# A change to a kernel

A Trainium2 kernel in Tile. Each change is traced through the code before it is run; then its result is given, and at the end why.

## The inputs

From the reference program:

~~~python
D_MODEL = 2048
BATCH = 1
SEQ = 256
DEPTH = 1
D_CONV = D_MODEL // 2
CONV_WIDTH = 3
N_HEADS = 16
N_KV_HEADS = 4
HEAD_DIM = 64
D_ATTN = N_HEADS * HEAD_DIM
D_KV = N_KV_HEADS * HEAD_DIM
WINDOW = 128
BLOCK = 128
ROPE_THETA = 10000.0
N_BRANCH = 2
D_FF = 5632
EPS = 1e-6
SPLIT_SIZES = (D_CONV, D_CONV, D_CONV, D_ATTN, D_KV, D_KV, D_MODEL, D_MODEL)
SPLIT_POINTS = tuple(int(p) for p in np.cumsum(SPLIT_SIZES)[:-1])
D_IN_PROJ = int(sum(SPLIT_SIZES))
kernel_name = "hybrid_gated_shortconv_swa_convffn"
_drawn_inputs = setup_inputs
def setup_inputs(seed: int = 0) -> dict:
    key = jax.random.key(seed)
    ks = jax.random.split(key, 16)
    f32 = jnp.float32
    def nrm(k, shape, fan_in):
        return jax.random.normal(k, shape, f32) * (fan_in ** -0.5)
    x = jax.random.normal(ks[0], (BATCH, SEQ, D_MODEL), f32)
    return {
        "x": x,
        "norm_mix_g": 1.0 + 0.02 * jax.random.normal(ks[1], (DEPTH, D_MODEL), f32),
        "w_in": nrm(ks[2], (DEPTH, D_MODEL, D_IN_PROJ), D_MODEL),
        "b_gate": 0.02 * jax.random.normal(ks[3], (DEPTH, N_BRANCH * D_MODEL), f32),
        "conv_a_w": nrm(ks[4], (DEPTH, CONV_WIDTH, D_CONV), CONV_WIDTH),
        "w_out_a": nrm(ks[5], (DEPTH, D_CONV, D_MODEL), D_CONV),
        "sink_logits": 0.5 * jax.random.normal(ks[6], (DEPTH, N_HEADS), f32),
        "w_o_attn": nrm(ks[7], (DEPTH, D_ATTN, D_MODEL), D_ATTN),
        "w_mix_out": nrm(ks[8], (DEPTH, D_MODEL, D_MODEL), D_MODEL),
        "norm_ffn_g": 1.0 + 0.02 * jax.random.normal(ks[9], (DEPTH, D_MODEL), f32),
        "ffn_w_up": nrm(ks[10], (DEPTH, D_MODEL, 2 * D_FF), D_MODEL),
        "ffn_conv_w": nrm(ks[11], (DEPTH, CONV_WIDTH, 2 * D_FF), CONV_WIDTH),
        "ffn_conv_b": 0.02 * jax.random.normal(ks[12], (DEPTH, 2 * D_FF), f32),
        "ffn_w_down": nrm(ks[13], (DEPTH, D_FF, D_MODEL), D_FF),
        "norm_final_g": 1.0 + 0.02 * jax.random.normal(ks[14], (D_MODEL,), f32),
    }
def setup_inputs(seed=0):
    import zlib
    import numpy as np
    out = dict(_drawn_inputs(seed))
    spreads = {}
    factors = {'norm_mix_g': 2.88,
     'b_gate': 8.0,
     'sink_logits': 64.0,
     'norm_ffn_g': 12.908,
     'ffn_conv_b': 13.439,
     'norm_final_g': 7.759}
    for name, (base, spread) in spreads.items():
        noise = np.random.default_rng([zlib.crc32(name.encode()), seed]).standard_normal(out[name].shape)
        drawn = base * np.exp(spread * noise) if base else spread * noise
        out[name] = __import__('jax').numpy.asarray(drawn.astype(out[name].dtype))
    for name, factor in factors.items():
        out[name] = (out[name] * factor).astype(out[name].dtype)
    return out
~~~

## The kernel

This version passes the check below. Lines that stand in the diff are not repeated here, as marked.

~~~python
from contextlib import ExitStack
import concourse.bass as bass
import concourse.tile as tile
from concourse import mybir
from concourse._compat import with_exitstack
F32 = mybir.dt.float32
F32R = mybir.dt.float32r
AF = mybir.ActivationFunctionType
ALU = mybir.AluOpType
AX = mybir.AxisListType
PSUM = bass.MemoryType.PSUM
P = 128
D = 2048
T = 256
KT = D // P
D_CONV = 1024
HEADS = 16
HD = 64
D_FF = 5632
FT = D_FF // P
EPS = 1e-6
WINDOW = 128
THETA = 10000.0
CH = 8
V_GMIX = 0
V_GFFN = V_GMIX + KT
V_GFIN = V_GFFN + KT
V_BGATE = V_GFIN + KT
V_CONVA = V_BGATE + 2 * KT
V_FCW = V_CONVA + 3 * 8
V_FCB = V_FCW + 3 * 2 * FT
V_SINK = V_FCB + 2 * FT
V_END = V_SINK + HEADS
# ... lines 34 to 45 stand in the diff
    lin = ctx.enter_context(tc.tile_pool(name="lin", bufs=4, space=PSUM))
    aps = ctx.enter_context(tc.tile_pool(name="aps", bufs=1, space=PSUM))
    x = cpool.tile([P, KT, T], F32, tag="x", name="x")
# ... lines 49 to 370 stand in the diff
    inv = np.float32(THETA) ** (-np.arange(half, dtype=np.float32) / np.float32(half))
    ang = (np.arange(T, dtype=np.float32)[:, None] * inv[None, :]).astype(np.float32).astype(np.float64)
    p = np.arange(P)
    c = np.zeros((P, C_END), np.float32)
# ... lines 375 to 383 stand in the diff
    import numpy as np
    def tiles(w):
        k, n = w.shape
        return np.ascontiguousarray(w.reshape(k // P, P, n // P, P).transpose(2, 1, 0, 3))
    def cols(v):
        return v.reshape(-1, P).T
    w = a["w_in"][0]
    cv, dc = 3 * D_CONV, D_CONV
    q0, k0, v0, g0 = cv, cv + 1024, cv + 1280, cv + 1536
    heads = [h for pair in PAIRS for h in pair]
    order = list(range(k0, k0 + 256)) + list(range(v0, v0 + 256))
    for h in heads:
        order += range(q0 + HD * h, q0 + HD * (h + 1))
    for j in range(8):
        for base in (dc, 2 * dc, 0):
            order += range(base + P * j, base + P * (j + 1))
    order += range(g0, g0 + 2 * D)
    up = []
    for i in range(FT):
        up += list(range(P * i, P * (i + 1))) + list(range(D_FF + P * i, D_FF + P * (i + 1)))
    att = [HD * h + d for h in heads for d in range(HD)]
    f32 = np.float32
    vec = np.concatenate(
        [
            cols(a["norm_mix_g"][0]),
            cols(a["norm_ffn_g"][0]),
            cols(a["norm_final_g"]),
            cols(a["b_gate"][0]),
            cols(a["conv_a_w"][0]),
            cols(a["ffn_conv_w"][0]),
            cols(a["ffn_conv_b"][0]),
            np.broadcast_to(a["sink_logits"][0], (P, HEADS)),
        ],
        axis=1,
    )
    return {
        "xT": np.ascontiguousarray(a["x"][0].T.reshape(KT, P, T).transpose(1, 0, 2)),
        "w_in": tiles(w[:, order]),
        "w_oa": tiles(a["w_out_a"][0]),
        "w_o": tiles(a["w_o_attn"][0][att, :]),
        "w_mix": tiles(a["w_mix_out"][0]),
        "w_up": tiles(a["ffn_w_up"][0][:, up]),
        "w_dn": tiles(a["ffn_w_down"][0]),
        "vec": np.ascontiguousarray(vec),
        "cst": _constants(),
    }
def kernel(**inputs):
    import numpy as _np
    import concourse.bacc as _bacc
    import concourse.tile as _tile
    from concourse.bass_utils import run_bass_kernel_spmd as _run
    nc = _bacc.Bacc("TRN2", target_bir_lowering=False, num_devices=1)
    arrays, args = {}, []
    for name, a in _layout({k: _np.asarray(v) for k, v in inputs.items()}).items():
        arrays[f"in_{name}_dram"] = a
        args.append(nc.dram_tensor(f"in_{name}_dram", a.shape, F32, kind="ExternalInput").ap())
    args.append(nc.dram_tensor("out_0_dram", (P, KT, T), F32, kind="ExternalOutput").ap())
    with _tile.TileContext(nc) as tc:
        hybrid_block_kernel(tc, *args)
    r = _run(nc, [arrays], core_ids=[0])
    o = r.results[0]["out_0_dram"]
    return _np.ascontiguousarray(o.transpose(2, 1, 0)).reshape(1, T, D)
~~~

## The check

Each version is built for the chip and then run in the instruction-level simulator with its race detector on. The run must end, and the outputs must be finite and agree with the reference within bounds. A version can fail by a data race, a semaphore race, a deadlock, NaN or inf, wrong values, a read of memory that it has not written, or a refusal by the build. The simulator fills memory that was never written with NaN and refuses most reads of bytes that still belong to an earlier tile. Tile gives a tile its slot at its first write; tiles of one tag take their slots in the order in which the code first writes them, while other ready work may be reordered; a deadlock over slots is found when the kernel is built. The race detector takes semaphore waits and drains, with what follows from them, as order. Queue order serves between TensorE's matmuls and transposes, except in the row-tile case below; on another engine it does not order a compute instruction's write after an earlier compute instruction's read, whatever the distance. It also counts as data races, when nothing orders them, two engines on one PSUM bank and 32-partition quadrant, reads included; two matmuls from different row tiles of one tiling mode into one bank and quadrant; and two Pool instructions in which different Q7 cores both read or both write the same 16 partitions, the cores being counted from each operand's start partition. A wait on an engine's compute instruction covers its earlier compute instructions. Most reads of SBUF or PSUM bytes last written under another tensor's name are refused, padding included.

## Change 1, to the kernel above

~~~diff
--- before.py
+++ after.py
@@ -34,12 +34,13 @@
 C_COS = 0
 C_SIN = C_COS + T
 C_MASK = C_SIN + T
-C_ID = C_MASK + 2 * T
+C_ID = C_MASK + T
 C_END = C_ID + P
 PAIRS = [(t, 4 + t) for t in range(4)] + [(8 + t, 12 + t) for t in range(4)]
 @with_exitstack
 def hybrid_block_kernel(ctx: ExitStack, tc: tile.TileContext, xT, w_in, w_oa, w_o, w_mix, w_up, w_dn, vec, cst, out):
     nc = tc.nc
+    ctx.enter_context(tc.manual_schedule())
     cpool = ctx.enter_context(tc.tile_pool(name="cpool", bufs=1))
     wpool = ctx.enter_context(tc.tile_pool(name="wpool", bufs=4))
     spool = ctx.enter_context(tc.tile_pool(name="spool", bufs=2))
@@ -49,322 +50,421 @@
     vt = cpool.tile([P, V_END], F32, tag="vt", name="vt")
     ct = cpool.tile([P, C_END], F32, tag="ct", name="ct")
     ones = cpool.tile([P, P], F32, tag="ones", name="ones")
-    nc.vector.memset(ones, 1.0 / D)
+    eps = cpool.tile([P, 1], F32, tag="eps", name="eps")
+    nsink = cpool.tile([P, HEADS], F32, tag="nsink", name="nsink")
     ident = ct[:, C_ID : C_ID + P]
-    nc.sync.dma_start(vt, vec)
     def col(i):
         return vt[:, i : i + 1]
-    def load(src, n):
-        raw = wpool.tile([P, CH, P], F32, tag="raw", name="raw")
-        nc.sync.dma_start(raw[:, :n, :], src)
-        hi = wpool.tile([P, CH, P], F32R, tag="whi", name="whi")
-        lo = wpool.tile([P, CH, P], F32R, tag="wlo", name="wlo")
-        nc.scalar.copy(hi[:, :n, :], raw[:, :n, :])
-        nc.vector.tensor_tensor(lo[:, :n, :], raw[:, :n, :], hi[:, :n, :], op=ALU.subtract)
-        return hi, lo
+    due, active = [], []
+    now, count = [0], [0]
+    def at(n, fn):
+        due.append((n, count[0], fn))
+        count[0] += 1
+    def later(n, fn):
+        at(now[0] + n, fn)
+    def begin(fn, *args):
+        g = fn(*args)
+        if hasattr(g, "send") and next(g, 0) != 0:
+            active.append(g)
+    def step():
+        for g in list(active):
+            if next(g, 0) == 0:
+                active.remove(g)
+    def finish():
+        while active:
+            step()
+    def run_due():
+        step()
+        while True:
+            ready = sorted(d for d in due if d[0] <= now[0])
+            if not ready:
+                return
+            due.remove(ready[0])
+            begin(ready[0][2])
+    FETCH, HI, LO = 5, 3, 2
+    def run(groups):
+        chunks = []
+        for size, jobs, pre in groups:
+            n = jobs[0][1]
+            for k0 in range(0, n, size):
+                for i, job in enumerate(jobs):
+                    chunks.append((job, k0, min(size, n - k0), pre if i == 0 else None))
+        raws, his, los, banks = {}, {}, {}, {}
+        def fetch(c):
+            (w, *_), k0, kn, pre = chunks[c]
+            if pre is not None:
+                pre(0, k0, kn)
+            raws[c] = wpool.tile([P, CH, P], F32, tag="raw", name="raw")
+            nc.sync.dma_start(raws[c][:, :kn, :], w[:, k0 : k0 + kn, :])
+        def high(c):
+            _, k0, kn, pre = chunks[c]
+            if pre is not None:
+                pre(1, k0, kn)
+            his[c] = wpool.tile([P, CH, P], F32R, tag="whi", name="whi")
+            nc.scalar.copy(his[c][:, :kn, :], raws[c][:, :kn, :])
+        def low(c):
+            _, k0, kn, pre = chunks[c]
+            if pre is not None:
+                pre(2, k0, kn)
+            los[c] = wpool.tile([P, CH, P], F32R, tag="wlo", name="wlo")
+            nc.vector.tensor_tensor(los[c][:, :kn, :], raws.pop(c)[:, :kn, :], his[c][:, :kn, :], op=ALU.subtract)
+        nxt = 0
+        for c, (job, k0, kn, _) in enumerate(chunks):
+            while nxt <= c + FETCH:
+                for fn, i in ((fetch, nxt), (high, nxt - FETCH + HI), (low, nxt - FETCH + LO)):
+                    if 0 <= i < len(chunks):
+                        fn(i)
+                nxt += 1
+            _, n, rhs, epi = job
+            if k0 == 0:
+                banks[id(job)] = lin.tile([P, 2 * T], F32, tag="ps", name="ps")
+            ps = banks[id(job)]
+            hi, lo = his.pop(c), los.pop(c)
+            for k in range(k0, k0 + kn):
+                a, i, last = rhs(k), k - k0, k == n - 1
+                if not last:
+                    nc.tensor.matmul(ps, hi[:, i, :], a, start=k == 0, stop=False)
+                nc.tensor.matmul(ps[:, 0:T], lo[:, i, :], a[:, 0:T], start=False, stop=False)
+                if last:
+                    nc.tensor.matmul(ps, hi[:, i, :], a, start=False, stop=True)
+            now[0] += 1
+            run_due()
+            if k0 + kn == n:
+                begin(epi, banks.pop(id(job)))
+        finish()
     def split(dst, src):
         nc.scalar.copy(dst[:, 0:T], src)
+        yield 1
         nc.vector.tensor_tensor(dst[:, T : 2 * T], src, dst[:, 0:T], op=ALU.subtract)
-    jobs = []
-    LOOK = 3
-    state = {"chunks": [], "next": 0}
-    def run(jobs):
-        chunks = []
-        for j, (src, n, rhs, epi) in enumerate(jobs):
-            for k0 in range(0, n, CH):
-                chunks.append((j, k0, min(CH, n - k0)))
-        loaded = {}
-        nxt = 0
-        ps = None
-        for c, (j, k0, kn) in enumerate(chunks):
-            while nxt < len(chunks) and nxt <= c + LOOK:
-                jj, kk, nn = chunks[nxt]
-                loaded[nxt] = load(jobs[jj][0][:, kk : kk + nn, :], nn)
-                nxt += 1
-            src, n, rhs, epi = jobs[j]
-            if k0 == 0:
-                ps = lin.tile([P, 2 * T], F32, tag="ps", name="ps")
-            hi, lo = loaded.pop(c)
-            for k in range(k0, k0 + kn):
-                a = rhs(k)
-                i = k - k0
-                if k < n - 1:
-                    nc.tensor.matmul(ps, hi[:, i, :], a, start=k == 0, stop=False)
-                    nc.tensor.matmul(ps[:, 0:T], lo[:, i, :], a[:, 0:T], start=False, stop=False)
-                else:
-                    nc.tensor.matmul(ps[:, 0:T], lo[:, i, :], a[:, 0:T], start=False, stop=False)
-                    nc.tensor.matmul(ps, hi[:, i, :], a, start=False, stop=True)
-            if k0 + kn == n:
-                epi(ps)
-    def total(ps, name="tot"):
+    def gsplit_hi(dst, src, g):
+        nc.scalar.mul(dst[:, 0:T], src, g)
+    def gsplit_lo(dst, src, g):
+        nc.vector.scalar_tensor_tensor(dst[:, T : 2 * T], src, g, dst[:, 0:T], op0=ALU.mult, op1=ALU.subtract)
+    def total(ps, dst=None):
         b = spool.tile([P, T], F32, tag="evb", name="evb")
         nc.scalar.copy(b, ps[:, T : 2 * T])
-        t = spool.tile([P, T], F32, tag="evt", name=name)
-        nc.vector.tensor_tensor(t, ps[:, 0:T], b, op=ALU.add)
-        return t
-    def inv_rms(acc, name):
+        yield 1
+        if dst is None:
+            dst = spool.tile([P, T], F32, tag="evt", name="evt")
+        nc.vector.tensor_tensor(dst, ps[:, 0:T], b, op=ALU.add)
+        return dst
+    def inv_rms(parts, name):
         ps = aps.tile([P, 2 * T], F32, tag="tp", name="nps")
-        nc.tensor.matmul(ps[:, 0:T], ones, acc, start=True, stop=True)
-        v = spool.tile([P, T], F32, tag="evb", name="nv")
+        for i, a in enumerate(parts):
+            nc.tensor.matmul(ps[:, 0:T], ones, a, start=i == 0, stop=i == len(parts) - 1)
+        ln = spool.tile([P, T], F32, tag="evb", name="ln")
+        nc.scalar.activation(ln, ps[:, 0:T], AF.Ln, bias=eps)
+        v = spool.tile([P, T], F32, tag="evt", name="nv")
         nc.vector.tensor_scalar(v, ps[:, 0:T], EPS, None, op0=ALU.add)
-        s = spool.tile([P, T], F32, tag="evt", name="ns")
-        nc.scalar.activation(s, v, AF.Sqrt)
-        r0 = spool.tile([P, T], F32, tag="sq", name="nr")
-        nc.vector.reciprocal(r0, s)
-        t = spool.tile([P, T], F32, tag="evt", name="nt")
+        r0 = spool.tile([P, T], F32, tag="sq", name="r0")
+        nc.scalar.activation(r0, ln, AF.Exp, scale=-0.5)
+        t = spool.tile([P, T], F32, tag="evs", name="nt")
         nc.vector.tensor_tensor(t, r0, r0, op=ALU.mult)
-        nc.vector.tensor_tensor(t, t, v, op=ALU.mult)
-        nc.vector.tensor_scalar(t, t, -0.5, 1.5, op0=ALU.mult, op1=ALU.add)
+        nc.vector.scalar_tensor_tensor(t, t, -0.5, v, op0=ALU.mult, op1=ALU.mult)
         r = cpool.tile([P, T], F32, tag="r", name=name)
-        nc.vector.tensor_tensor(r, r0, t, op=ALU.mult)
+        nc.vector.scalar_tensor_tensor(r, t, 1.5, r0, op0=ALU.add, op1=ALU.mult)
         return r
     def conv3(dst, src, w0, w1, w2, bias):
         if bias is None:
-            nc.vector.tensor_scalar(dst, src, w1, None, op0=ALU.mult)
+            nc.scalar.mul(dst, src, w1)
         else:
             nc.scalar.activation(dst, src, AF.Identity, bias=bias, scale=w1)
+        yield 1
         nc.vector.scalar_tensor_tensor(dst[:, 1:T], src[:, 0 : T - 1], w0, dst[:, 1:T], op0=ALU.mult, op1=ALU.add)
         nc.vector.scalar_tensor_tensor(
             dst[:, 0 : T - 1], src[:, 1:T], w2, dst[:, 0 : T - 1], op0=ALU.mult, op1=ALU.add
         )
-    xs = cpool.tile([P, KT, 2 * T], F32R, tag="A", name="xs")
-    acc1 = spool.tile([P, T], F32, tag="acc", name="acc1", bufs=1)
-    def gsplit(dst, src, g):
-        nc.scalar.mul(dst[:, 0:T], src, g)
-        nc.vector.scalar_tensor_tensor(dst[:, T : 2 * T], src, g, dst[:, 0:T], op0=ALU.mult, op1=ALU.subtract)
-    for c in range(4):
-        nc.scalar.dma_start(x[:, 4 * c : 4 * c + 4, :], xT[:, 4 * c : 4 * c + 4, :])
-    nc.scalar.dma_start(ct, cst)
-    def norm_x():
-        for k in range(KT):
-            gsplit(xs[:, k, :], x[:, k, :], col(V_GMIX + k))
     def sumsq(k, src, acc):
-        sq = spool.tile([P, T], F32, tag="sq", name="sq")
-        nc.gpsimd.tensor_tensor(sq if k else acc, src, src, op=ALU.mult)
+        sq = spool.tile([P, T], F32, tag="sq", name="sq") if k else acc
+        nc.gpsimd.tensor_tensor(sq, src, src, op=ALU.mult)
         if k:
             nc.gpsimd.tensor_tensor(acc, acc, sq, op=ALU.add)
-    norm_x()
-    for k in range(KT):
-        sumsq(k, x[:, k, :], acc1)
-    B = cpool.tile([P, 2 * 8, 2 * T], F32R, tag="B", name="ya_att")
-    yin, att = B[:, 0:8, :], B[:, 8:16, :]
-    ms = None
-    with tc.tile_pool(name="p1", bufs=1) as p1:
-        gates = p1.tile([P, 2 * KT, T], F32, tag="gates", name="gates")
-        qk = p1.tile([P, 10, T], F32, tag="qk", name="qk")
-        vtok = p1.tile([P, 2, T], F32, tag="vtok", name="vtok")
-        rr = {}
-        def r1():
-            if "r" not in rr:
-                rr["r"] = inv_rms(acc1, "r1")
-            return rr["r"]
-        def scaled(ps, dst=None):
-            t = total(ps)
-            if dst is None:
-                dst = spool.tile([P, T], F32, tag="evs", name="evs")
-            nc.vector.tensor_tensor(dst, t, r1(), op=ALU.mult)
-            return dst
-        def epi_qk(i):
-            def f(ps):
-                scaled(ps, qk[:, i, :])
-                if i == 1:
-                    rope(0, 2)
-                elif i > 1 and i % 4 == 1:
-                    rope(i - 3, i + 1)
-            return f
-        def rope(a, b):
-            rot = p1.tile([P, 4, T], F32, tag="rot", name="rot")
-            for s, d in ((32, 0), (0, 32), (96, 64), (64, 96)):
-                nc.gpsimd.dma_start(rot[d : d + 32, 0 : b - a, :], qk[s : s + 32, a:b, :])
-            for i in range(a, b):
-                nc.gpsimd.tensor_tensor(rot[:, i - a, :], rot[:, i - a, :], ct[:, C_SIN : C_SIN + T], op=ALU.mult)
-                nc.gpsimd.tensor_tensor(qk[:, i, :], qk[:, i, :], ct[:, C_COS : C_COS + T], op=ALU.mult)
-                nc.gpsimd.tensor_tensor(qk[:, i, :], qk[:, i, :], rot[:, i - a, :], op=ALU.add)
-        def epi_v(i):
-            def f(ps):
-                v = scaled(ps)
-                tp = aps.tile([P, 2, T], F32, tag="tp", name="vtp")
-                for b in range(2):
-                    nc.tensor.transpose(tp[:, b, 0:P], v[:, b * P : (b + 1) * P], ident)
-                nc.vector.tensor_copy(vtok[:, :, i * P : (i + 1) * P], tp[:, :, 0:P])
-            return f
-        probs = {}
-        def att_scores(t):
-            kv = t // 4
-            sc = [aps.tile([P, 2, T], F32, tag=f"s{e}", name=f"s{e}") for e in range(2)]
+    nc.scalar.dma_start(vt[:, 0:V_BGATE], vec[:, 0:V_BGATE])
+    nc.vector.memset(ones, 1.0 / D)
+    nc.vector.memset(eps, EPS)
+    nc.scalar.preload_act_table_set("natural_log_exp_and_others")
+    xs = cpool.tile([P, KT, 2 * T], F32R, tag="A", name="xs")
+    sq1 = cpool.tile([P, KT, T], F32, tag="B", name="sq1")
+    def pre_x(stage, k0, kn):
+        if stage == 0 and k0 == 0:
+            for a, b in ((0, 2), (2, 4), (4, 8), (8, 12), (12, 16)):
+                if a == 8:
+                    nc.sync.dma_start(vt[:, V_BGATE:], vec[:, V_BGATE:])
+                nc.sync.dma_start(x[:, a:b, :], xT[:, a:b, :])
+            nc.sync.dma_start(ct, cst)
+        for k in range(k0, k0 + kn):
+            if stage == 1:
+                gsplit_hi(xs[:, k, :], x[:, k, :], col(V_GMIX + k))
+            elif stage == 2:
+                gsplit_lo(xs[:, k, :], x[:, k, :], col(V_GMIX + k))
+        if stage == 2:
+            nc.scalar.square(sq1[:, k0 : k0 + kn, :], x[:, k0 : k0 + kn, :])
+            if k0:
+                nc.gpsimd.tensor_tensor(sq1[:, 0:4, :], sq1[:, 0:4, :], sq1[:, k0 : k0 + kn, :], op=ALU.add)
+    rr = {}
+    def r1():
+        nc.gpsimd.tensor_tensor(sq1[:, 0:2, :], sq1[:, 0:2, :], sq1[:, 2:4, :], op=ALU.add)
+        rr["r"] = inv_rms([sq1[:, 0, :], sq1[:, 1, :]], "r1")
+        nc.vector.tensor_scalar(nsink, vt[:, V_SINK : V_SINK + HEADS], -1.0, None, op0=ALU.mult)
+    p0 = ctx.enter_context(ExitStack())
+    box = {}
+    def scaled(ps, dst=None):
+        t = yield from total(ps)
+        if dst is None:
+            dst = spool.tile([P, T], F32, tag="evs", name="evs")
+        nc.vector.tensor_tensor(dst, t, rr["r"], op=ALU.mult)
+        return dst
+    p1 = p0.enter_context(tc.tile_pool(name="p1", bufs=1))
+    qs = p1.tile([P, 8, 2, T], F32R, tag="qs", name="qs")
+    kh = p1.tile([P, 2, 2, T], F32R, tag="kh", name="kh")
+    kl = p1.tile([P, 2, 2, T], F32R, tag="kl", name="kl")
+    vtok = p1.tile([P, 2, T], F32, tag="vtok", name="vtok")
+    def rope(raw):
+        rot = p1.tile([P, 2, T], F32, tag="rot", name="rot")
+        for s, d in ((32, 0), (0, 32), (96, 64), (64, 96)):
+            nc.gpsimd.dma_start(rot[d : d + 32], raw[s : s + 32])
+        for i in range(2):
+            nc.gpsimd.tensor_tensor(raw[:, i, :], raw[:, i, :], ct[:, C_COS : C_COS + T], op=ALU.mult)
+            nc.gpsimd.tensor_tensor(rot[:, i, :], rot[:, i, :], ct[:, C_SIN : C_SIN + T], op=ALU.mult)
+            nc.gpsimd.tensor_tensor(raw[:, i, :], raw[:, i, :], rot[:, i, :], op=ALU.add)
+    def move(dst, src):
+        nc.gpsimd.dma_start(dst.bitcast(F32), src.bitcast(F32))
+    def rope_k(raw):
+        rope(raw)
+        for _ in range(3):
+            yield 1
+        for e in range(2):
+            nc.scalar.copy(kh[:, :, e, :], raw)
+        yield 1
+        for e in range(2):
+            nc.vector.tensor_tensor(kl[:, :, e, :], raw, kh[:, :, e, :], op=ALU.subtract)
+        for a in (kh, kl):
+            move(a[64:128, :, 0, :], a[0:64, :, 0, :])
+            move(a[0:64, :, 1, :], a[64:128, :, 1, :])
+    def rope_q(raw, t):
+        rope(raw)
+        for _ in range(3):
+            yield 1
+        for e in range(2):
+            nc.scalar.copy(qs[:, t : t + 2, e, :], raw)
+        yield 1
+        lo = p1.tile([P, 2, T], F32R, tag="qlo", name="qlo")
+        nc.vector.tensor_tensor(lo, raw, qs[:, t : t + 2, 0, :], op=ALU.subtract)
+        move(qs[64:128, t : t + 2, 0, :], lo[0:64])
+        move(qs[0:64, t : t + 2, 1, :], lo[64:128])
+    def epi_qk(i, ps):
+        if i % 2 == 0:
+            box["qk"] = p1.tile([P, 2, T], F32, tag="qkraw", name="qkraw", bufs=2)
+        raw = box["qk"]
+        yield from scaled(ps, raw[:, i % 2, :])
+        if i == 1:
+            yield from rope_k(raw)
+        elif i % 2 == 1:
+            yield from rope_q(raw, i - 3)
+    def epi_v(i, ps):
+        v = p1.tile([P, T], F32, tag="vraw", name="vraw", bufs=2)
+        yield from scaled(ps, v)
+        yield 1
+        tp = aps.tile([P, 2, T], F32, tag="tp", name="vtp")
+        for b in range(2):
+            nc.tensor.transpose(tp[:, b, 0:P], v[:, b * P : (b + 1) * P], ident)
+        yield 1
+        nc.scalar.copy(vtok[:, :, i * P : (i + 1) * P], tp[:, :, 0:P])
+    probs = {}
+    mask = ct[:, C_MASK : C_MASK + T]
+    def att_scores(t, e):
+        kv = t // 4
+        sc = aps.tile([P, 2, T], F32, tag=f"s{e}", name=f"s{e}")
+        for n in range(2):
+            q = qs[:, t, e, n * P : (n + 1) * P]
+            nc.tensor.matmul(sc[:, n, :], q, kh[:, kv, e, :], start=True, stop=False)
+            nc.tensor.matmul(sc[:, n, :], q, kl[:, kv, e, :], start=False, stop=True)
+        h = PAIRS[t][e]
+        sink, ns = col(V_SINK + h), nsink[:, h : h + 1]
+        flat = sc.rearrange("p n t -> p (n t)")
+        nc.vector.tensor_tensor(flat[:, P : 3 * P], flat[:, P : 3 * P], mask, op=ALU.add)
+        st = p1.tile([P, 8], F32, tag="st", name="st", bufs=4)
+        mx, nm, den, es = (st[:, 2 * i : 2 * i + 2] for i in range(4))
+        nc.vector.tensor_reduce(mx, sc, axis=AX.X, op=ALU.max, negate=True)
+        nc.vector.tensor_scalar(nm, mx, HD**-0.5, ns, op0=ALU.mult, op1=ALU.min)
+        yield 1
+        p = p1.tile([P, 2, T], F32, tag="p", name="p", bufs=3)
+        for n in range(2):
+            nc.scalar.activation(
+                p[:, n, :], sc[:, n, :], AF.Exp, bias=nm[:, n : n + 1], scale=HD**-0.5, accum_out=den[:, n : n + 1]
+            )
+        nc.scalar.activation(es, nm, AF.Exp, bias=sink)
+        yield 1
+        nc.vector.tensor_tensor(den, den, es, op=ALU.add)
+        nc.vector.reciprocal(den, den)
+        for n in range(2):
+            nc.vector.tensor_scalar(p[:, n, :], p[:, n, :], den[:, n : n + 1], None, op0=ALU.mult)
+        probs[t, e] = p
+    def att_turn(t, e):
+        p = probs.pop((t, e))
+        tp = aps.tile([P, 2, T], F32, tag="tp", name="ptp")
+        for b in range(2):
             for n in range(2):
-                for e in range(2):
-                    h = slice(64 * e, 64 * e + 64)
-                    nc.tensor.matmul(
-                        sc[e][:, n, :], qk[h, 2 + t, n * P : (n + 1) * P], qk[h, kv, :], start=True, stop=True
-                    )
+                nc.tensor.transpose(tp[:, b, n * P : (n + 1) * P], p[:, n, b * P : (b + 1) * P], ident)
+        yield 1
+        pT = p1.tile([P, 2, T], F32, tag="pT", name="pT", bufs=2)
+        nc.scalar.copy(pT, tp)
+        probs[t, e] = pT
+    def att_out(t):
+        kv = t // 4
+        o = aps.tile([P, 2 * T], F32, tag="av", name="av")
+        pT = [probs.pop((t, e)) for e in range(2)]
+        for b in range(2):
             for e in range(2):
-                sink = col(V_SINK + PAIRS[t][e])
-                p = p1.tile([P, 2, T], F32, tag="p", name="p", bufs=3)
-                probs[t, e] = p
-                msk = ct[:, C_MASK : C_MASK + 2 * T].rearrange("p (n t) -> p n t", n=2)
-                nc.vector.scalar_tensor_tensor(p, sc[e], HD**-0.5, msk, op0=ALU.mult, op1=ALU.add)
-                st = p1.tile([P, 8], F32, tag="st", name="st", bufs=4)
-                mx, nm, den, es = (st[:, 2 * i : 2 * i + 2] for i in range(4))
-                nc.vector.tensor_reduce(mx, p, axis=AX.X, op=ALU.max)
-                nc.vector.tensor_scalar(nm, mx, sink, -1.0, op0=ALU.max, op1=ALU.mult)
-                for n in range(2):
-                    nc.scalar.activation(
-                        p[:, n, :], p[:, n, :], AF.Exp, bias=nm[:, n : n + 1], accum_out=den[:, n : n + 1]
-                    )
-                nc.scalar.activation(es, nm, AF.Exp, bias=sink)
-                nc.vector.tensor_tensor(den, den, es, op=ALU.add)
-                nc.vector.reciprocal(den, den)
-                for n in range(2):
-                    nc.vector.tensor_scalar(p[:, n, :], p[:, n, :], den[:, n : n + 1], None, op0=ALU.mult)
-        def att_out(t):
-            kv = t // 4
-            o = aps.tile([P, 2 * T], F32, tag="av", name="av")
-            for e in range(2):
-                p = probs.pop((t, e))
-                tp = aps.tile([P, 2, T], F32, tag="tp", name="ptp")
-                for b in range(2):
-                    for n in range(2):
-                        nc.tensor.transpose(tp[:, b, n * P : (n + 1) * P], p[:, n, b * P : (b + 1) * P], ident)
-                pT = p1.tile([P, 2, T], F32, tag="pT", name="pT", bufs=2)
-                nc.scalar.copy(pT, tp)
                 v0 = 128 * kv + 64 * e
-                for b in range(2):
-                    nc.tensor.matmul(
-                        o[64 * e : 64 * e + 64, 0:T], vtok[:, b, v0 : v0 + HD], pT[:, b, :], start=b == 0, stop=b == 1
-                    )
-            split(att[:, t, :], o[:, 0:T])
-        tasks = []
-        for t in range(9):
-            if t < 8:
-                tasks.append(lambda t=t: att_scores(t))
-            if t > 0:
-                tasks.append(lambda t=t: att_out(t - 1))
-        conv = {}
-        def epi_conv(j, what):
-            def f(ps):
-                z = p1.tile([P, T], F32, tag="cvz", name=f"cv{what}", bufs=4)
-                scaled(ps, z)
-                conv[what] = z
-                if what == "v":
-                    u = conv["c"]
-                    nc.vector.tensor_tensor(u, u, z, op=ALU.mult)
-                    y = p1.tile([P, T], F32, tag="cvz", name="cvy", bufs=4)
-                    conv3(y, u, col(V_CONVA + j), col(V_CONVA + 8 + j), col(V_CONVA + 16 + j), None)
-                    conv["y"] = y
-                elif what == "b":
-                    y = conv["y"]
-                    nc.vector.tensor_tensor(y, y, z, op=ALU.mult)
-                    split(yin[:, j, :], y)
-                if tasks:
-                    tasks.pop(0)()
-            return f
-        def epi_gate(i):
-            def f(ps):
-                z = scaled(ps)
-                nc.scalar.activation(gates[:, i, :], z, AF.Sigmoid, bias=col(V_BGATE + i))
-                if tasks:
-                    tasks.pop(0)()
-            return f
-        def epi_ya(m):
-            def f(ps):
-                t = total(ps)
-                nc.vector.tensor_tensor(gates[:, m, :], gates[:, m, :], t, op=ALU.mult)
-            return f
-        xr = lambda k: xs[:, k, :]
-        m = 0
-        for i in range(2):
-            jobs.append((w_in[m], KT, xr, epi_qk(i)))
-            m += 1
-        for i in range(2):
-            jobs.append((w_in[m], KT, xr, epi_v(i)))
-            m += 1
-        for i in range(8):
-            jobs.append((w_in[m], KT, xr, epi_qk(2 + i)))
-            m += 1
-        for j in range(8):
-            for what in "cvb":
-                jobs.append((w_in[m], KT, xr, epi_conv(j, what)))
-                m += 1
-        for i in range(2 * KT):
-            jobs.append((w_in[m], KT, xr, epi_gate(i)))
-            m += 1
-        for m in range(KT):
-            jobs.append((w_oa[m], 8, lambda k: yin[:, k, :], epi_ya(m)))
-        box = {}
-        def merged():
-            if "m" not in box:
-                box["m"] = cpool.tile([P, KT, 2 * T], F32R, tag="A", name="ms")
-            return box["m"]
-        def hsplit():
-            if "h" not in box:
-                box["h"] = cpool.tile([P, KT, 2 * T], F32R, tag="B", name="hs")
-            return box["h"]
-        def epi_yb(m):
-            def f(ps):
-                t = total(ps)
-                nc.vector.tensor_tensor(t, t, gates[:, KT + m, :], op=ALU.mult)
-                nc.vector.tensor_tensor(t, t, gates[:, m, :], op=ALU.add)
-                split(merged()[:, m, :], t)
-            return f
-        acc2 = spool.tile([P, T], F32, tag="acc", name="acc2", bufs=1)
-        def epi_mix(m):
-            def f(ps):
-                t = total(ps)
-                nc.vector.tensor_tensor(x[:, m, :], x[:, m, :], t, op=ALU.add)
-                gsplit(hsplit()[:, m, :], x[:, m, :], col(V_GFFN + m))
-                sumsq(m, x[:, m, :], acc2)
-            return f
-        for m in range(KT):
-            jobs.append((w_o[m], 8, lambda k: att[:, k, :], epi_yb(m)))
-        for m in range(KT):
-            jobs.append((w_mix[m], KT, lambda k: merged()[:, k, :], epi_mix(m)))
-        run(jobs)
-    with tc.tile_pool(name="p2", bufs=1) as p2:
-        actA = cpool.tile([P, KT, 2 * T], F32R, tag="A", name="actA")
-        actC = p2.tile([P, FT - KT, 2 * T], F32R, tag="actC", name="actC")
-        act = lambda k: actA[:, k, :] if k < KT else actC[:, k - KT, :]
-        rr2 = {}
-        half = {}
-        def epi_up(i, which):
-            c = i + which * FT
-            def f(ps):
-                if "r" not in rr2:
-                    rr2["r"] = inv_rms(acc2, "r2")
-                t = total(ps)
-                nc.vector.tensor_tensor(t, t, rr2["r"], op=ALU.mult)
-                y = p2.tile([P, T], F32, tag=f"up{which}", name=f"up{which}", bufs=2)
-                conv3(y, t, col(V_FCW + c), col(V_FCW + 2 * FT + c), col(V_FCW + 4 * FT + c), col(V_FCB + c))
-                if which == 0:
-                    s = p2.tile([P, T], F32, tag="sg", name="sg", bufs=2)
-                    nc.scalar.activation(s, y, AF.Sigmoid)
-                    nc.vector.tensor_tensor(s, s, y, op=ALU.mult)
-                    half["a"] = s
-                else:
-                    s = half["a"]
-                    nc.vector.tensor_tensor(s, s, y, op=ALU.mult)
-                    split(act(i), s)
-            return f
-        acc3 = spool.tile([P, T], F32, tag="acc", name="acc3", bufs=1)
-        def epi_dn(m):
-            def f(ps):
-                t = total(ps)
-                nc.vector.tensor_tensor(x[:, m, :], x[:, m, :], t, op=ALU.add)
-                sumsq(m, x[:, m, :], acc3)
-            return f
-        hs = box["h"]
-        jobs2 = []
-        for i in range(FT):
-            for which in range(2):
-                jobs2.append((w_up[2 * i + which], KT, lambda k: hs[:, k, :], epi_up(i, which)))
-        for m in range(KT):
-            jobs2.append((w_dn[m], FT, act, epi_dn(m)))
-        run(jobs2)
-        r3 = inv_rms(acc3, "r3")
-        for m in range(KT):
-            nc.vector.scalar_tensor_tensor(x[:, m, :], x[:, m, :], col(V_GFIN + m), r3, op0=ALU.mult, op1=ALU.mult)
-            if m % 4 == 3:
-                nc.sync.dma_start(out[:, m - 3 : m + 1, :], x[:, m - 3 : m + 1, :])
+                nc.tensor.matmul(
+                    o[64 * e : 64 * e + 64, 0:T], vtok[:, b, v0 : v0 + HD], pT[e][:, b, :], start=b == 0, stop=b == 1
+                )
+        yield 1
+        yield from split(box["B"][:, 8 + t, :], o[:, 0:T])
+    conv = {}
+    def epi_conv(j, what, ps):
+        z = p1.tile([P, T], F32, tag="cvz", name=f"cv{what}", bufs=4)
+        conv[what] = z
+        yield from scaled(ps, z)
+        if what == "v":
+            u = conv["c"]
+            nc.vector.tensor_tensor(u, u, z, op=ALU.mult)
+            yield 1
+            y = p1.tile([P, T], F32, tag="cvz", name="cvy", bufs=4)
+            conv["y"] = y
+            yield from conv3(y, u, col(V_CONVA + j), col(V_CONVA + 8 + j), col(V_CONVA + 16 + j), None)
+        elif what == "b":
+            y = conv["y"]
+            nc.vector.tensor_tensor(y, y, z, op=ALU.mult)
+            yield 1
+            yield from split(box["B"][:, j, :], y)
+    xr = lambda k: xs[:, k, :]
+    def start_b():
+        box["B"] = cpool.tile([P, 16, 2 * T], F32R, tag="B", name="ya_att")
+    first = []
+    for i in range(2):
+        first.append((w_in[i], KT, xr, lambda ps, i=i: at(13, lambda: epi_qk(i, ps))))
+    first.append((w_in[2], KT, xr, lambda ps: at(13, lambda: epi_v(0, ps))))
+    at(13, r1)
+    groups = [(4, first, pre_x)]
+    def single(w, n, rhs, epi, size=CH):
+        return (size, [(w, n, rhs, epi)], None)
+    groups.append(single(w_in[3], KT, xr, lambda ps: epi_v(1, ps)))
+    for i in range(8):
+        groups.append(single(w_in[4 + i], KT, xr, lambda ps, i=i: epi_qk(2 + i, ps)))
+    for j in range(8):
+        for w, what in enumerate("cvb"):
+            groups.append(single(w_in[12 + 3 * j + w], KT, xr, lambda ps, j=j, what=what: epi_conv(j, what, ps)))
+    at(14, start_b)
+    for t in range(8):
+        for n, fn in (
+            (0, lambda t=t: att_scores(t, 0)),
+            (3, lambda t=t: att_scores(t, 1)),
+            (5, lambda t=t: att_turn(t, 0)),
+            (8, lambda t=t: att_turn(t, 1)),
+            (10, lambda t=t: att_out(t)),
+        ):
+            at(26 + 11 * t // 2 + n, fn)
+    run(groups)
+    assert not due, due
+    p0.close()
+    p1 = p0.enter_context(tc.tile_pool(name="p1b", bufs=1))
+    gates = p1.tile([P, 2 * KT, T], F32, tag="gates", name="gates")
+    B = box["B"]
+    def epi_gate(i, ps):
+        z = yield from scaled(ps)
+        yield 1
+        nc.scalar.activation(gates[:, i, :], z, AF.Sigmoid, bias=col(V_BGATE + i))
+    def epi_ya(m, ps):
+        t = yield from total(ps)
+        nc.vector.tensor_tensor(gates[:, m, :], gates[:, m, :], t, op=ALU.mult)
+    def merged():
+        if "m" not in box:
+            box["m"] = cpool.tile([P, KT, 2 * T], F32R, tag="A", name="ms")
+        return box["m"]
+    def hsplit():
+        if "h" not in box:
+            box["h"] = cpool.tile([P, KT, 2 * T], F32R, tag="B", name="hs")
+        return box["h"]
+    def epi_yb(m, ps):
+        t = yield from total(ps)
+        nc.vector.tensor_tensor(t, t, gates[:, KT + m, :], op=ALU.mult)
+        nc.vector.tensor_tensor(t, t, gates[:, m, :], op=ALU.add)
+        yield 1
+        yield from split(merged()[:, m, :], t)
+    acc2 = spool.tile([P, T], F32, tag="acc", name="acc2", bufs=1)
+    def epi_mix(m, ps):
+        t = yield from total(ps)
+        nc.vector.tensor_tensor(x[:, m, :], x[:, m, :], t, op=ALU.add)
+        yield 1
+        gsplit_hi(hsplit()[:, m, :], x[:, m, :], col(V_GFFN + m))
+        sumsq(m, x[:, m, :], acc2)
+        yield 1
+        gsplit_lo(hsplit()[:, m, :], x[:, m, :], col(V_GFFN + m))
+    groups = []
+    for i in range(2 * KT):
+        groups.append(single(w_in[36 + i], KT, xr, lambda ps, i=i: epi_gate(i, ps)))
+    for m in range(KT):
+        groups.append(single(w_oa[m], 8, lambda k: B[:, k, :], lambda ps, m=m: epi_ya(m, ps)))
+    for m in range(KT):
+        groups.append(single(w_o[m], 8, lambda k: B[:, 8 + k, :], lambda ps, m=m: epi_yb(m, ps)))
+    for m in range(KT):
+        groups.append(single(w_mix[m], KT, lambda k: merged()[:, k, :], lambda ps, m=m: epi_mix(m, ps)))
+    run(groups)
+    p0.close()
+    p2 = p0.enter_context(tc.tile_pool(name="p2", bufs=1))
+    actA = cpool.tile([P, KT, 2 * T], F32R, tag="A", name="actA")
+    actC = p2.tile([P, FT - KT, 2 * T], F32R, tag="actC", name="actC")
+    act = lambda k: actA[:, k, :] if k < KT else actC[:, k - KT, :]
+    hs = box["h"]
+    half = {}
+    def r2():
+        rr["r"] = inv_rms([acc2], "r2")
+    def epi_up(i, which, ps):
+        c = i + which * FT
+        t = yield from scaled(ps)
+        yield 1
+        y = p2.tile([P, T], F32, tag=f"up{which}", name=f"up{which}", bufs=2)
+        yield from conv3(y, t, col(V_FCW + c), col(V_FCW + 2 * FT + c), col(V_FCW + 4 * FT + c), col(V_FCB + c))
+        if which == 0:
+            yield 1
+            s = p2.tile([P, T], F32, tag="sg", name="sg", bufs=2)
+            half[i] = s
+            nc.scalar.activation(s, y, AF.Sigmoid)
+            yield 1
+            nc.vector.tensor_tensor(s, s, y, op=ALU.mult)
+        else:
+            s = half.pop(i)
+            nc.vector.tensor_tensor(s, s, y, op=ALU.mult)
+            yield 1
+            yield from split(act(i), s)
+    acc3 = spool.tile([P, T], F32, tag="acc", name="acc3", bufs=1)
+    def epi_dn(m, ps):
+        t = yield from total(ps)
+        h = x[:, m, :]
+        nc.vector.tensor_tensor(h, h, t, op=ALU.add)
+        if m < KT - 1:
+            sumsq(m, h, acc3)
+        else:
+            sq = spool.tile([P, T], F32, tag="sq", name="sq")
+            nc.scalar.square(sq, h)
+            rr["r"] = inv_rms([acc3, sq], "r3")
+        nc.scalar.mul(h, h, col(V_GFIN + m))
+    groups = []
+    for i in range(FT):
+        for which in range(2):
+            epi = lambda ps, i=i, which=which: epi_up(i, which, ps)
+            groups.append(single(w_up[2 * i + which], KT, lambda k: hs[:, k, :], epi))
+    for m in range(KT):
+        groups.append(single(w_dn[m], FT, act, lambda ps, m=m: epi_dn(m, ps)))
+    at(now[0] + 1, r2)
+    at(now[0] + 2 * 2 * FT + 4, lambda: nc.scalar.preload_act_table_set("natural_log_exp_and_others"))
+    run(groups)
+    for m in range(KT):
+        nc.vector.tensor_tensor(x[:, m, :], x[:, m, :], rr["r"], op=ALU.mult)
+        if m % 2 == 1:
+            (nc.sync if m % 4 == 1 else nc.scalar).dma_start(out[:, m - 1 : m + 1, :], x[:, m - 1 : m + 1, :])
 def _constants():
     import numpy as np
     half = HD // 2
@@ -375,9 +475,9 @@
     c[:, C_COS : C_COS + T] = np.cos(ang).T[p % half]
     sign = np.where(p % HD < half, -1.0, 1.0)[:, None]
     c[:, C_SIN : C_SIN + T] = sign * np.sin(ang).T[p % half]
-    q = np.arange(T).reshape(2, P).T[:, :, None]
-    k = np.arange(T)[None, None, :]
-    c[:, C_MASK : C_MASK + 2 * T] = np.where(np.abs(q - k) <= WINDOW, 0.0, -1e30).reshape(P, 2 * T)
+    q, k = p[:, None], np.arange(P)[None, :]
+    c[:, C_MASK : C_MASK + P] = np.where(k + P - q <= WINDOW, 0.0, -1e30)
+    c[:, C_MASK + P : C_MASK + T] = np.where(q + P - k <= WINDOW, 0.0, -1e30)
     c[:, C_ID : C_ID + P] = np.eye(P)
     return c
 def _layout(a):
~~~

### Trace

1. The diff, in order.
 - Constants: the mask shrinks from 512 to 256 columns. `manual_schedule()` is entered. `eps` and `nsink` are new in `cpool`.
 - `run` becomes a chunk pipeline (fetch c+5, high c+3, low c+2). Epilogues become generators, advanced once per chunk by `step()`.
 - `split`, `total` and `conv3` gain yields. `inv_rms` uses Ln/Exp.
 - `sq1` sits in tag B. Input DMAs are staged through `pre_x`.
 - Attention uses F32R `qs`/`kh`/`kl` halves moved by DMA, adds the mask in PSUM and is timed with `at`.
 - Pools p1, p1b and p2 follow one another. `epi_yb`, `epi_mix`, `epi_up` and `epi_dn` are deferred. The final norm multiplies by g before r.

2. Mask. `flat[:, P:3P]` is n=0, keys 128..255, then n=1, keys 0..127. The untouched corners have |q-k| at most 127. The two blocks test `k+P-q` and `q+P-k` against 128, which are the right distances. `negate=True` gives -max, and `nm` = min(-max/8, -sink), as before. This closes.

3. Weight slots. At `fetch(c+5)` the raws c+2..c+5 are live, because `low(c+1)` is already issued: 4 of 4. At `high(c+3)` the his c..c+3 are live: 4 of 4. Lows reach c+2: 3 of 4. At c=0, nxt runs 0..5, `high(0)` comes at nxt=2 and `low(0)` at nxt=3, both before the first matmul.

4. First group: 3 jobs in chunks of 4, so chunks 0..11, in three lin banks. `w_in[3]` takes the fourth in chunks 12 and 13. At now=13 r1 runs first (count 0), then the epilogues of jobs 0, 1 and 2. Does tag `evb` (2 slots) lock? The order is ln, b0, b1, b2. b2 needs b0's slot, and b0's reader is the VectorE add issued at now=14. On VectorE only r1's ops and `low(15)` precede that add. `low(15)` needs `high(15)`, which was issued ahead of b2's copy. ScalarE waits, VectorE advances, and no cycle appears in the queues.

5. PSUM: lin 4, plus tp, av, s0 and s1, is 8 banks. In `att_scores` the start at n=1 clears bits after n=0 has finished, and the data stays. In `att_out` e=0 writes quadrants 0-1 and e=1 writes 2-3. The Trainium skill's PSUM page states that groups in different quadrants of one bank are independent, so the interleaving by b holds.

6. Attention operands. `qs[:,t,0]` has hi in 0..63 and lo in 64..127, and e=1 mirrors it. `kh` holds one head's hi in both halves. The two matmuls give (qh+ql)(kh+kl). Timing: `epi_qk(3)` begins at now=18, rope is at 19, the copy at 22, lo and moves at 23. `att_scores(0,0)` is at 26. For t=2 the moves are at 27 and the scores at 37. Turn (0,1) stores its pT at 35 and `att_out(0)` pops it at 36. The last, t=7, is 26+38+10=74 of 78 chunks, so `due` empties.

7. Space at its tightest, p2.
 - `cpool`: 16384+1888+3584+512+32+64+32768+32768+1024 = 89024.
 - `wpool` 49152, `spool` 9216, p2 57344+4096+2048 = 63488. Total 210880 against about 212992.
 
 It fits.

8. Norm: t = r0²·(-0.5)·v, r = (t+1.5)·r0 is the Newton step. `eps` is memset before Ln reads it. GpSimd touches only SBUF, from partition 0.

9. Deferred writes against matmul reads within one `run`. For the down projection, let c be the last up chunk. `epi_up(43,1)` begins after c. Steps after c+1..c+5 do scaled; conv start; conv end and the product; hi copy; lo. `act(43)` is first read in the sixth down chunk, c+6 (k=40..43). The write is emitted just before it, so this closes.

10. The same question for `merged()`: is `ms[:, 15, :]` written before `w_mix[0]` reads it? `w_o` jobs have n=8, one chunk each. Let c be the chunk of `w_o[15]`. After it, `run_due()` runs and then `begin(epi, ...)` starts `epi_yb(15)`: the copy to `evb`, then `yield 1`.
 - Chunk c+1: `w_mix[0]`, k=0..7. The step after it does the add, the gate multiply and add, then `yield 1`.
 - Chunk c+2: `w_mix[0]`, k=8..15. Its matmuls take `merged()[:, 15, :]`.
 - The step after c+2 issues `nc.scalar.copy(dst[:, 0:T], src)`; the step after c+3 issues the lo half.
 
 So the read of k=15 is emitted before either write.

11. Does anything flush between them? `finish()` comes only after the chunk loop. The `w_o` and `w_mix` jobs are in one `groups` list with one `run(groups)`. `run_due` steps once per chunk. For m=14, begun after c-1, the steps after c, c+1 and c+2 do the adds, the hi copy and the lo: its lo columns 256..511 are also written after chunk c+2's matmuls. For m=13 the lo comes after c+1, in time. The fault is therefore all of slice 15 and half of slice 14.

12. What does that read find? `ms` reuses tag A, whose slot held `xs`. Those bytes were last written as `xs`. Dependencies are traced in code order, so the read has no writer to wait for, and the later copy becomes a write after the read. A reordering would keep the copy behind the matmul. The read meets another tile's data on every schedule.

13. Remaining places. Phase one ends in `finish()` before B is read by `w_oa` and `w_o`. `hs` is completed by `finish()` before the up jobs. `r2` is issued at now+1, and its first use is at the third step. These close.

14. Forecast: the slot wait in step 4 has no visible cycle. The premature read of `ms` slices 14 and 15 is certain, and in the simulator it should be refused as bytes belonging to `xs`, before any output value is compared.

Verdict before the run: it reads memory that it has not written, or goes out of bounds (chance of passing: 4 in 100).

### Result

The version read memory that it had not written, or went out of bounds.

~~~text
RuntimeError: Attempt to read data for sbuf tensor ms_4835 (id: 818) accessed memory that's potentially conflicting with
  - xs_82 (line 186, id: 12)
~~~

## Trying a fix

Steps 10 to 12 found this fault. The message's `ms_4835` is the `merged()` tile and `xs_82` is the earlier tag A tile whose bytes `w_mix[0]` meets in slices 14 and 15. Those k values have to be read after the last `split` of `epi_yb`.

~~~diff
--- before.py
+++ after.py
@@ -410,6 +410,8 @@
     for m in range(KT):
         groups.append(single(w_o[m], 8, lambda k: B[:, 8 + k, :], lambda ps, m=m: epi_yb(m, ps)))
-    for m in range(KT):
-        groups.append(single(w_mix[m], KT, lambda k: merged()[:, k, :], lambda ps, m=m: epi_mix(m, ps)))
+    mix = [(w_mix[m], KT, lambda k: merged()[:, k, :], lambda ps, m=m: epi_mix(m, ps)) for m in range(KT)]
+    groups.append((4, mix[:3], None))
+    for job in mix[3:]:
+        groups.append((CH, [job], None))
     run(groups)
     p0.close()
~~~

With c the chunk of `w_o[15]`, slices 12 to 15 are first read in chunk c+10, while the last low half is written after c+3. Three open `lin` banks fit the four, since `epi_yb(15)` reads its bank after c+1, and the weight slot counts are unchanged. Epilogues of consecutive chunks already occur with `w_o`. The main risk is a second fault in the up and down phase, which the first run never reached. Chance of passing: 86 in 100.

The patched version passed the check.

The pass confirms the reordered reads and that no second fault stood behind them in the up and down phases; it says nothing of a chip, where the patched version was not run. The patch cures the fault by moving the reads of the late slices behind their writes. No flush is added, and Tile can now make those reads wait for their writes; the deferred epilogues and the single `run(groups)` stay, and it gives up `w_mix`'s one-job-at-a-time order at its start.

## Why change 1 failed

Tile takes dependencies from the order in which the code emits accesses, so a read emitted before its write waits for nothing. Refusing an earlier tile's bytes is the check's rule, but the code settles the harm on a chip: leftover `xs` values would be multiplied into `x` (not run). Before the change each `epi(ps)` ran to its end before the next job.

The trace in hindsight. The forecast was right. Step 10 decided it, by counting yields against the two chunks of `w_mix[0]`; step 11 added the lo half of slice 14, and step 12 named `xs`.

The sums recount: 210880 bytes, 78 chunks, last `at` at 74.

The message comes from a read in the running program, so the build had finished. That settles the slot doubt of step 4 and the space sum of step 7. The patched version's pass bears out steps 9 and 13 for the phase behind the fault.

To carry over. When an epilogue is split into parts emitted one per chunk, count the chunks from a producer's last job to the first consumer chunk that reads its last slices, and compare with the parts still pending, wherever both sit in one `run` with no `finish()` between.
